# A change to a kernel

A Trainium2 kernel in raw Bass. Each change is traced through the code before it is run; then its result is given, and at the end why.

## The inputs

From the reference program:

~~~python
D_MODEL = 1024
BATCH = 1
SEQ = 1024
DEPTH = 1
CHUNK = 64
N_MEM = 256
RMS_EPS = 1e-6
ATT_HEADS = 16
ATT_KV_HEADS = 2
ATT_HEAD_DIM = 64
ATT_GROUP = ATT_HEADS // ATT_KV_HEADS
ATT_DIM = ATT_HEADS * ATT_HEAD_DIM
KV_DIM = ATT_KV_HEADS * ATT_HEAD_DIM
ATT_WINDOW = 128
WIN_CHUNKS = ATT_WINDOW // CHUNK
BAND = WIN_CHUNKS * CHUNK
NEG_INF = -1e30
RWKV_HEAD = 64
RWKV_HEADS = D_MODEL // RWKV_HEAD
RWKV_DIM = RWKV_HEADS * RWKV_HEAD
LORA_W = 64
LORA_A = 64
LORA_G = 128
RWKV_SHIFT_SIZES = (RWKV_DIM, RWKV_DIM, RWKV_DIM, LORA_W, LORA_A, LORA_G)
RWKV_SHIFT_DIM = 3 * RWKV_DIM + LORA_W + LORA_A + LORA_G
GN_EPS = 64e-5
IN_SIZES = (ATT_DIM, KV_DIM, KV_DIM, RWKV_SHIFT_DIM, D_MODEL, D_MODEL)
D_IN = ATT_DIM + 2 * KV_DIM + RWKV_SHIFT_DIM + 2 * D_MODEL
X_HEADS = 4
X_HEAD_DIM = D_MODEL // X_HEADS
D_FF = 2816
kernel_name = 'hybrid_swa_sinks_rwkv7_macaron_block'
~~~

The reference program's inputs, by name, type and shape:

~~~text
x: float32 [1, 1024, 1024]
mem: float32 [1, 256, 1024]
ffn1_norm: float32 [1, 1024]
ffn1_w_gate: float32 [1, 1024, 2816]
ffn1_w_up: float32 [1, 1024, 2816]
ffn1_w_down: float32 [1, 2816, 1024]
mix_norm: float32 [1, 1024]
w_in: float32 [1, 1024, 6656]
attn_sinks: float32 [1, 16]
rwkv_mu: float32 [1, 3328]
rwkv_w0: float32 [1, 1024]
rwkv_w2: float32 [1, 64, 1024]
rwkv_a0: float32 [1, 1024]
rwkv_a2: float32 [1, 64, 1024]
rwkv_g2: float32 [1, 128, 1024]
rwkv_k_k: float32 [1, 1024]
rwkv_k_a: float32 [1, 1024]
rwkv_r_k: float32 [1, 16, 64]
rwkv_ln_w: float32 [1, 1024]
rwkv_ln_b: float32 [1, 1024]
w_out: float32 [1, 1024, 1024]
cross_norm: float32 [1, 1024]
mem_norm: float32 [1, 1024]
w_cq: float32 [1, 1024, 1024]
w_ckv: float32 [1, 1024, 2048]
w_co: float32 [1, 1024, 1024]
ffn2_norm: float32 [1, 1024]
ffn2_w_gate: float32 [1, 1024, 2816]
ffn2_w_up: float32 [1, 1024, 2816]
ffn2_w_down: float32 [1, 2816, 1024]
final_norm: float32 [1024]
~~~

## The kernel

This version passes the check below. Parts that the changes do not touch are left out, as marked.

~~~python
import concourse.bass as bass
from concourse import mybir
from contextlib import ExitStack
import numpy as np
F32 = mybir.dt.float32
F32R = mybir.dt.float32r
ACT = mybir.ActivationFunctionType
ALU = mybir.AluOpType
AX = mybir.AxisListType
# ... lines 10 to 16 stand in the diff
HALF = 512
NF = 2816 // P
CH = 64
NC = HALF // CH
PAIRS = 8
NMEM = 256
MT = NMEM // P
# ... lines 24 to 26 left out
LEVELS = [2, 4, 8, 16, 32]
# ... lines 28 to 32 left out
        "gb": 5632}
def constants():
    row, col = np.arange(P)[:, None], np.arange(P)[None, :]
    i, j = row % CH, np.arange(CH)[None, :]
# ... lines 37 to 43 stand in the diff
    parts["join1"] = joins(1, i, j)
    parts["base_upto"] = np.concatenate([joins(1, j, i), i <= j], 1)
# ... lines 46 to 52 stand in the diff
        at += a.shape[1]
    return np.concatenate([np.asarray(a, np.float32) for a in parts.values()], 1), where
def build(nc, d, out, x_spill, m_spill, h_spill, a_spill):
    table, where = constants()
    ctx = ExitStack()
    with ctx:
        def sem(name):
            return ctx.enter_context(nc.semaphore(name))
        BASE = BASE_WORDS
        arena = ctx.enter_context(nc.sbuf_tensor("arena", [P, BASE], F32))
        opened = []
        work = [None]
        bank = ctx.enter_context(nc.psum_tensor("bank", [P, 8, 512], F32))
# ... lines 66 to 92 left out
        def open_work(scope):
            work[0] = scope.enter_context(nc.sbuf_tensor(f"work{len(opened)}", [P, SBUF_WORDS - BASE], F32))
            opened.append(1)
        def c(name):
            at, n = where[name]
            return cst[:, at:at + n]
# ... lines 99 to 138 left out
        class Norm:
# ... lines 140 to 204 left out
            def dve(self, dve, squared_before=False, ready=None):
# ... lines 206 to 209 left out
                V.tensor_scalar(sums_in[:, 0:nb], bank[:, 6, 0:2 * nb].rearrange("p (a b) -> p a b", b=2), 1.0 / D,
                                RMS_EPS, ALU.mult, ALU.add).then_inc(self.averaged, 1)
# ... lines 212 to 216 left out
                for kt in range(KT):
# ... lines 218 to 221 left out
                    V.scalar_tensor_tensor(out=self.sq[kt % 2] if self.parts else self.dst[:, kt],
                                           in0=self.src[:, kt], scalar=gain(self.name, kt), in1=factor,
                                           op0=ALU.mult, op1=ALU.mult).then_inc(self.done, 1)
# ... lines 225 to 238 left out
        def ffn(done, w_gate, w_up, w_down, norm_name):
# ... lines 240 to 244 left out
            def sem(name):
                own.append(scope.enter_context(nc.semaphore(f"{name}{done}")))
                return own[-1]
            def two_parts(name, *dims):
                return [scope.enter_context(nc.sbuf_tensor(f"{name}_{part}{done}", [P, *dims], F32R))
                        for part in ("high", "low")]
            work[0] = scope.enter_context(nc.sbuf_tensor(f"ffn_work{done}", [P, raw_words + 2 * T // 2 + post_words],
# ... lines 252 to 278 left out
            def flat(t):
                return t.rearrange("p a b -> p (a b)")
# ... lines 281 to 303 left out
            with nc.Block() as block:
                @block.sync
                def _(sp):
# ... lines 307 to 319 left out
                    for i in range(4):
                        sp.dma_start(x_spill[:, 2 * i * T:2 * (i + 1) * T], flat(xT[:, 2 * i:2 * i + 2])).then_inc(
# ... lines 322 to 324 left out
                    for g in range(GROUPS):
# ... lines 326 to 330 left out
                        elif g + 2 == GROUPS:
# ... lines 332 to 334 left out
                            sp.dma_start(flat(xT), x_spill[:, :]).then_inc(s_back, 16)
# ... lines 336 to 421 left out
                def _(act):
                    A = nc.scalar.activation
# ... lines 424 to 450 left out
                    def round_input(k):
                        for kt in range(KT // 2):
# ... lines 453 to 458 left out
                            A(h[0][:, k, kt], input_at[k][:, kt], ACT.Copy).then_inc(s_bhigh, 1)
                    def copy(g, m, e):
# ... lines 461 to 463 left out
                        A(post[2 * m + e], bank[:, A_BANK[e], :], ACT.Copy).then_inc(s_copied, 1)
                    def silu(g, m):
# ... lines 466 to 472 left out
                        A(dst, src, ACT.Silu).then_inc(s_silu, 1)
# ... lines 474 to 518 left out
                def _(dve):
# ... lines 520 to 548 left out
                    def add(g, m):
                        first, bk, k = {0: (0, C_BANK, 1), 1: (4, B_BANK, 3), 2: (2, B_BANK, 6)}[m]
                        for e in range(2):
                            dve.wait_ge(s_prod, products_done(PRODUCTS * g + k, e))
                            dve.wait_ge(s_copied, 6 * g + {0: 0, 1: 4, 2: 2}[m] + e + 1)
                            V.tensor_tensor(post[first + e], bank[:, bk[e], :], post[first + e],
                                            ALU.add).then_inc(s_added, 1)
# ... lines 556 to 609 left out
                    def add_down(n):
                        if n == 0:
                            dve.wait_ge(s_back, 16)
                        for o in range(KT):
                            xs = xT[:, o, n * HALF:(n + 1) * HALF]
                            dve.wait_ge(s_down, KT * n + o + 1)
                            V.scalar_tensor_tensor(out=xs, in0=bank[:, BANK_OF[o], :], scalar=0.5, in1=xs,
                                                   op0=ALU.mult, op1=ALU.add).then_inc(s_out, 1)
# ... lines 618 to 657 left out
        def shared():
# ... lines 659 to 675 left out
            with nc.Block() as block:
# ... lines 677 to 737 left out
                def _(act):
                    def round_panel(j):
# ... lines 740 to 742 left out
                        nc.scalar.activation(pw[0][:, j % 2], panel[j % 3], ACT.Copy).then_inc(s_phigh, 1)
# ... lines 744 to 748 left out
                    for j in range(5):
# ... lines 750 to 753 left out
                        nc.scalar.activation(dst[j], bank[:, b:b + 2, :].rearrange("p a b -> p (a b)"),
                                             ACT.Copy).then_inc(s_stored, 1)
# ... lines 756 to 760 left out
                def _(dve):
                    nrm.dve(dve)
                    dve.wait_ge(s_pad, 3)
                    for j, dst in enumerate([uT, ugT]):
                        dve.wait_ge(s_stored, 4 + j)
                        nc.vector.tensor_sub(diff[:], raw[:, j, 0:T], raw[:, j, 1:T + 1]).then_inc(s_mix, 1)
                        dve.wait_ge(s_mix, 2 * j + 1)
                        nc.vector.scalar_tensor_tensor(out=dst[:], in0=diff[:], scalar=par_u[:, j:j + 1],
                                                       in1=raw[:, j, 1:T + 1], op0=ALU.mult,
                                                       op1=ALU.add).then_inc(s_mix, 1)
# ... lines 771 to 777 left out
                    nc.vector.tensor_scalar(ugT[:], ugT[:], 0.5, 0.5, ALU.mult, ALU.add).then_inc(s_u, 1)
# ... lines 779 to 781 left out
        def mixer():
            own = ExitStack()
            a = Space(xT.rearrange("p a b -> p (a b)"))
            a2 = Space(own.enter_context(nc.sbuf_tensor("mix_work", [P, free_words], F32)))
            ITER = 2 * PAIRS
# ... lines 787 to 790 left out
            prob, prob_t = a(NC, P), a(NC, P)
            base, before = ([a(NC, P) for _ in range(2)] for _ in range(2))
            assert a.at == KT * T
            scaled = a2(NC, 2, CH)
            g_out, oa, bonus = ([a2(HALF) for _ in range(2)] for _ in range(3))
            ar = [a2(NC, 3, CH) for _ in range(2)]
            zraw, zsave = a2(3, HALF + 1), a2(3, PAIRS)
            q_t, ga_t, gb_t = a2(HALF), a2(HALF), a2(HALF)
            lora = a2(2, P)
            km, rm, vm, kp = a2(HALF), a2(HALF), a2(HALF), a2(HALF)
            mixed = [km, rm, vm]
            ld, cum, pin = a2(HALF), a2(HALF), a2(HALF)
            kk, av, t1, t2, g_raw = a2(HALF), a2(HALF), a2(HALF), a2(HALF), a2(HALF)
            b_tok, k_tok, v_tok = ([a2(NC, CH) for _ in range(2)] for _ in range(3))
            state = a2(PAIRS, 2, CH)
            p1, sa = a2(CH), a2(CH)
            y_sb, yc, ysq = a2(HALF), a2(HALF), a2(HALF)
# ... lines 808 to 814 stand in the diff
            b_ch, k_ch = scaled[:, :, 0, :], scaled[:, :, 1, :]
            xt = [t[:, :, 0:CH] for t in base]
            def by_chunk(t):
                return t.rearrange("p (a b) -> p a b", a=NC)
# ... lines 819 to 825 stand in the diff
                if name not in sems:
                    sems[name] = own.enter_context(nc.semaphore(name))
                return sems[name]
            def hs(t, e):
                return t[e * CH:(e + 1) * CH]
            def over_chunks(m, n=NC):
                return m.unsqueeze(1).broadcast_to([m.shape[0], n, m.shape[1]])
            def two(bk):
                return bank[:, bk:bk + 2, :].rearrange("p a (c b) -> p (a c) b", b=P)
            def one(bk):
                return bank[:, bk, :].rearrange("p (c b) -> p c b", b=CH)
            def four(bk):
# ... lines 838 to 846 stand in the diff
            s_raw = [sem(f"mix_panel_loaded{j}") for j in range(2)]
            s_lora = sem("lora_panels_loaded")
            s_zero = sem("mix_zeroed")
            s_half = [sem(f"second_half_loaded{kt}") for kt in range(KT)]
# ... lines 851 to 853 left out
            def col(unit):
                return COLS[PROJ[unit % NP]] + (unit // NP % PAIRS) * P
            with nc.Block() as block:
                @block.sync
                def _(sp):
# ... lines 859 to 865 left out
                    def load_lora(i):
# ... lines 867 to 870 left out
                        sp.dma_start(lora[CH:P, 0, :], d["a2"][:, at:at + P]).then_inc(s_lora, 16)
                        sp.dma_start(lora[:, 1, :], d["g2"][:, at:at + P]).then_inc(s_lora, 16)
                    def write_merged(b):
                        sp.wait_ge(S("merged_ready"), b + 1)
                        at = b % PAIRS * T + b // PAIRS * HALF
                        sp.dma_start(m_spill[:, at:at + HALF], mrg[b % 2][:]).then_inc(s_mw[b % 2], 16)
                    def load_second_half():
                        sp.wait_ge(S("proj_ready"), NP * PAIRS)
                        for kt in range(KT):
                            for w in range(2):
                                sp.dma_start(hA[w][:, kt].bitcast(F32),
                                             h_spill[w, :, kt * HALF:(kt + 1) * HALF]).then_inc(s_half[kt], 16)
# ... lines 883 to 897 left out
                    for j in range(2):
                        sp.wait_ge(s_mw[j], 16 * PAIRS)
                @block.gpsimd
                def _(pool):
                    G = nc.gpsimd
# ... lines 903 to 910 left out
                    def prepare(i):
                        p, live, out = i % PAIRS, i < ITER, i > 1
                        if live:
                            pool.wait_ge(S("proj_stored"), NP * i + 3)
                            if i < PAIRS:
                                G.tensor_copy(zsave[:, :, p:p + 1], zraw[:, :, HALF:HALF + 1]).then_inc(
                                    S("edge_copied"), 1)
                            else:
                                G.tensor_copy(zraw[:, :, 0:1], zsave[:, :, p:p + 1]).then_inc(S("edge_copied"), 1)
# ... lines 920 to 924 left out
                            for j in range(3):
                                G.tensor_tensor(mixed[j][:], zraw[:, j, 0:HALF], zraw[:, j, 1:1 + HALF],
                                                ALU.subtract).then_inc(S("diff_ready"), 1)
                            pool.wait_ge(S("cum_ready"), i + 1)
                            G.tensor_tensor(pex[:], cum[:], ld[:], ALU.subtract).then_inc(
                                S("cum_before_ready"), 1)
                        next_panel(i, 0)
                        if live:
                            pool.wait_ge(S("kk_sums_stored"), i + 1)
                            G.tensor_tensor(root[:], root_in[:], minus_half[:], ALU.pow).then_inc(
                                S("kk_rooted"), 1)
                            pool.wait_ge(S("den_ready"), i + 1)
                            G.tensor_tensor(prob[:], prob[:], den.unsqueeze(2).broadcast_to([P, NC, P]),
                                            ALU.mult).then_inc(S("probs_ready"), 1)
                        next_panel(i, 1)
# ... lines 940 to 946 stand in the diff
                            pool.wait_ge(S("var_stored"), i - 1)
                            G.tensor_tensor(root[:], root_in[:], minus_half[:], ALU.pow).then_inc(
                                S("var_rooted"), 1)
# ... lines 950 to 952 left out
                    def solve(i):
                        pool.wait_ge(S("x_copied"), i + 1)
                        G.tensor_tensor(x_st[:], x_st[:], over_chunks(c("join1")), ALU.mult).then_inc(
                            S("x_joined"), 1)
# ... lines 957 to 962 stand in the diff
                    for unit in range(NP + 2):
                        subtract_panel(unit)
                    for i in range(ITER + 2):
                        prepare(i)
                        if i < ITER:
                            solve(i)
                @block.tensor
                def _(pe):
                    mm = nc.tensor.matmul
                    def heads(out, lhs, rhs, start=True, stop=True):
                        for e in range(2):
                            last = mm(hs(out, e), hs(lhs, e), hs(rhs, e), start=start, stop=stop)
                        return last
# ... lines 976 to 988 left out
                    def prepare(i):
                        live, out, more = i < ITER, i > 1, i + 1 < ITER
# ... lines 991 to 993 left out
                        def seen(name, k=1, j=1):
                            pe.wait_ge(S(name), i * k + j)
# ... lines 996 to 1007 left out
                        if more:
                            if i > 0:
                                pe.wait_ge(S("xt_added"), 10 * i)
                            project(first)
                        if out:
                            seen_out("y_stored")
                            seen_out("state_ready", NC, NC)
                            mm(bank[:, C, :], c("centre"), y_sb[:], start=True, stop=True).then_inc(
# ... lines 1016 to 1067 left out
                    def solve(i):
                        b, live, back = i - 1, i < ITER, 0 < i <= ITER
                        pb = b % PAIRS
                        cur, old = ar[i % 2], ar[b % 2]
                        base_old, before_old, xt_old = base[b % 2], before[b % 2], xt[b % 2]
                        b_old, k_old, v_old = b_tok[b % 2], k_tok[b % 2], v_tok[b % 2]
                        xt_new = xt[i % 2]
                        def seen(name, k=1, j=1):
                            pe.wait_ge(S(name), i * k + j)
                        def seen_back(name, k=1, j=1):
                            pe.wait_ge(S(name), b * k + j)
# ... lines 1079 to 1086 left out
                        def by_heads(bk, lhs, rhs, chunks):
                            for m, n in enumerate(chunks):
                                last = heads(one(bk)[:, m, :], lhs(n), rhs(n))
                            return last
                        def to_other(out, lhs, rhs):
                            for e in range(2):
                                last = mm(hs(out, 1 - e), hs(lhs, e), hs(rhs, e), start=True, stop=True)
                            return last
                        def score_slot(s):
                            every = range(NC)
                            if s == 0:
                                seen("rows_ready", 4, 4)
                                seen("oa_ready")
                                for n in every:
                                    heads(one(F0)[:, n, :], cur[:, n, 0, :], b_ch[:, n, :])
                                    last = to_other(one(F3)[:, n, :], cur[:, n, 0, :], b_ch[:, n, :])
                                last.then_inc(S("n_ready"), 1)
                            elif s == 1:
                                scores(F1, b_ch, 0).then_inc(S("b_scores_ready"), 1)
                            elif s == 2:
# ... lines 1107 to 1113 stand in the diff
                                         every).then_inc(S("b_tok_ready"), 1)
                            elif s == 4:
                                seen("x_copied")
                                scores(F3, k_ch, 0).then_inc(S("k_scores_ready"), 1)
                            elif s == 5:
# ... lines 1119 to 1124 stand in the diff
                                seen("base_stored", 2, 1)
                                by_heads(F1, lambda n: k_ch[:, n, :], lambda n: cur[:, n, 2, :],
                                         every).then_inc(S("k_tok_ready"), 1)
                        def level_slot(n, k, beside=None):
                            q = k % 2
                            chunks = range(4 * q, 4 * q + 4)
                            if k < 2:
                                if n == 0:
                                    seen("xt0_ready", 2, q + 1)
                                    if q == 0:
                                        seen("base_stored", 2, 2)
# ... lines 1136 to 1144 stand in the diff
                                        chain_step(*beside, m - 1)
                            else:
                                seen("z_stored", 10, 2 * n + 1 + q)
                                if n == 0:
                                    seen("x0_ready")
                                    if q == 0:
                                        seen("before_stored", 2, 2)
                                        seen("v_tok_stored")
                                    else:
                                        seen("b_tok_stored")
                                        seen("k_tok_stored")
                                else:
                                    seen("x_added", 8, 2 * n - 1 + q)
                                for m, at in enumerate(chunks):
                                    grown = to_other(one(TB[q])[:, m, :], x_st[:, at, :], z_st[:, at, :])
                                    if m == 3:
                                        grown.then_inc(S("xt_grown"), 1)
                                    if n < 4:
                                        last = heads(one(XB[q])[:, m, :], z_st[:, at, :], x_st[:, at, :])
                                if n < 4:
                                    last.then_inc(S("x_grown"), 1)
                        def outputs(n, part=None):
                            y = one(Y)[:, n, :]
                            if part in (None, 0):
                                heads(y, v_old[:, n, :], before_old[:, n, CH:P], stop=False)
                            if part in (None, 1):
                                heads(y, state[:, pb, n % 2, :], old[:, n, 1, :], start=False, stop=False)
                                heads(y, sa, base_old[:, n, CH:P], start=False).then_inc(S("y_ready"), 1)
                        def chain_step(n, k, part=None):
                            if k == 0:
                                if part in (None, 0):
                                    seen_back("state_ready", NC, n)
                                    heads(bank[:, C, 0:CH], before_old[:, n, 0:CH], v_old[:, n, :], stop=False)
                                    heads(bank[:, C, 0:CH], old[:, n, 0, :], state[:, pb, n % 2, :],
                                          start=False).then_inc(S("p1_ready"), 1)
                                if n > 0 and part != 0:
                                    outputs(n - 1, part and part - 1)
                            elif k == 1:
                                if part in (None, 0):
                                    seen_back("p1_stored", NC, n + 1)
                                    heads(bank[:, C, CH:2 * CH], xt_old[:, n, :], p1).then_inc(S("sa_ready"), 1)
                            else:
                                if part in (None, 0):
# ... lines 1188 to 1193 stand in the diff
                            seen_back("xt_added", 10, 10)
                            if i > 1:
# ... lines 1196 to 1202 stand in the diff
                                level_slot(*quarter(s), beside=step)
                                continue
                            elif live:
                                level_slot(*quarter(s))
                            if step:
                                chain_step(*step)
                        if back:
                            outputs(NC - 1)
# ... lines 1211 to 1213 left out
                    for i in range(ITER + 2):
                        prepare(i)
                        if i <= ITER:
                            solve(i)
                @block.scalar
                def _(act):
                    A = nc.scalar.activation
                    def round_panel(unit):
                        if unit < UNITS:
# ... lines 1223 to 1225 left out
                            A(pw[0][:, unit % 2], raw[unit % 2], ACT.Copy).then_inc(S("panel_high"), 1)
# ... lines 1227 to 1243 left out
                    def prepare(i):
                        live, out = i < ITER, i > 1
                        p = i % PAIRS
                        def seen(name, k=1, j=1):
                            act.wait_ge(S(name), i * k + j)
# ... lines 1249 to 1254 left out
                        if out:
                            seen_out("y_ready", NC, NC)
                            A(y_sb[:], bank[:, Y, :], ACT.Copy).then_inc(S("y_stored"), 1)
                        if live:
# ... lines 1259 to 1264 left out
                            A(ld[:], ld[:], ACT.Copy, bias=C_DECAY, scale=C_DECAY).then_inc(S("ld_ready"), 1)
                            seen("mixed", 3, 1)
                            A(t1[:], km[:], ACT.Square, scale=par_of("k_k", p)).then_inc(S("kk_squared"), 1)
                            A(kk[:], km[:], ACT.Copy, scale=par_of("k_k", p)).then_inc(S("kk_unscaled"), 1)
                            seen("att_shifted")
                            A(flat(prob), flat(prob), ACT.Exp).then_inc(S("att_exp_done"), 1)
                            A(es[:], mx[:], ACT.Exp, bias=par_of("sink", p), scale=-1.0).then_inc(
                                S("att_exp_done"), 1)
                            seen("cum_ready")
                            A(pin[:], cum[:], ACT.Exp).then_inc(S("decay_ready"), 1)
                        next_unit(0)
                        if live:
                            seen("cum_before_ready")
                            A(pinv[:], cum[:], ACT.Exp, scale=-1.0).then_inc(S("decay_ready"), 1)
                            A(pex[:], pex[:], ACT.Exp).then_inc(S("exclusive_ready"), 1)
                        if out:
                            seen_out("centred")
                            A(ysq[:], bank[:, C, :], ACT.Square).then_inc(S("yc_squared"), 1)
                            A(yc[:], bank[:, C, :], ACT.Copy).then_inc(S("yc_stored"), 1)
                        if live:
                            seen("lora_ready", 2, 2)
                            A(g_raw[:], bank[:, F0, :], ACT.Copy, scale=0.5).then_inc(S("g_stored"), 1)
                        next_unit(1)
                        next_unit(2)
                        if live:
                            seen("probs_transposed")
                            A(flat(prob_t), flat(bank[:, F2:F2 + 2, :]), ACT.Copy, scale=0.5).then_inc(
                                S("prob_t_stored"), 1)
                        next_unit(3)
                        if live:
                            seen("bonus_used")
                            A(bonus[i % 2][:], bonus[i % 2][:], ACT.Identity, bias=par_of("ln_b", p),
                              scale=1.0).then_inc(S("bonus_ready_ln"), 1)
                        next_unit(4)
# ... lines 1299 to 1304 stand in the diff
                            act.wait_ge(S(name), b * NC + n + 1)
# ... lines 1306 to 1311 stand in the diff
                                A(flat(b_tok[i % 2]), bank[:, P1, :], ACT.Copy).then_inc(S("b_tok_stored"), 1)
                            elif live and s == 6:
                                seen("v_tok_ready")
                                A(flat(v_tok[i % 2]), bank[:, F0, :], ACT.Copy).then_inc(S("v_tok_stored"), 1)
# ... lines 1316 to 1329 stand in the diff
                    round_panel(1)
                    for unit in range(NP):
                        store(unit)
                        round_panel(unit + 2)
                    for i in range(ITER + 2):
                        prepare(i)
                        if i <= ITER:
                            solve(i)
                @block.vector
                def _(dve):
# ... lines 1340 to 1345 left out
                    def after(step):
                        dve.wait_ge(S("dve_step"), step)
                    def prepare(i):
                        live, out = i < ITER, i > 1
                        p, b2 = i % PAIRS, i - 2
                        cur = ar[i % 2]
                        def seen(name, k=1, j=1):
                            dve.wait_ge(S(name), i * k + j)
                        def seen_out(name, k=1, j=1):
                            dve.wait_ge(S(name), b2 * k + j)
                        def mix(j, mu):
                            seen("diff_ready", 3, j + 1)
                            V.scalar_tensor_tensor(out=mixed[j][:], in0=mixed[j][:], scalar=par_of(mu, p),
                                                   in1=zraw[:, j, 1:1 + HALF], op0=ALU.mult,
                                                   op1=ALU.add).then_inc(S("mixed"), 1)
                        def store_var():
                            seen_out("var_ready")
                            V.tensor_scalar(root_in[:], bank[:, Y, 0:8].rearrange("p (a b) -> p a b", a=4),
                                            1.0 / CH, GN_EPS, ALU.mult, ALU.add).then_inc(S("var_stored"), 1)
                        if live:
# ... lines 1366 to 1382 left out
                            V.tensor_tensor_scan(cum[:], c("keep"), ld[:], 0.0, ALU.mult,
                                                 ALU.add).then_inc(S("cum_ready"), 1)
# ... lines 1385 to 1403 left out
                            V.tensor_tensor(k_ch, by_chunk(kp), by_chunk(pinv), ALU.mult).then_inc(
                                S("rows_ready"), 1)
                            seen("kk_rooted")
                            V.tensor_copy(spread, root[:].unsqueeze(3).broadcast_to([P, 4, 2, CH])).then_inc(
                                S("kk_spread"), 1)
                            V.tensor_tensor(cur[:, :, 1, :], by_chunk(rm), by_chunk(pin), ALU.mult).then_inc(
                                S("rows_ready"), 1)
                            V.scalar_tensor_tensor(out=t1[:], in0=rm[:], scalar=par_of("r_k", p), in1=kp[:],
                                                   op0=ALU.mult, op1=ALU.mult).then_inc(S("rk_ready"), 1)
# ... lines 1413 to 1421 left out
                            V.scalar_tensor_tensor(out=cur[:, :, 0, :], in0=by_chunk(kk), scalar=-1.0,
                                                   in1=by_chunk(pex), op0=ALU.mult, op1=ALU.mult).then_inc(
                                                       S("rows_ready"), 1)
                            after(made)
                            V.scalar_tensor_tensor(out=b_ch, in0=by_chunk(t2), scalar=0.5, in1=by_chunk(pinv),
                                                   op0=ALU.mult, op1=ALU.mult).then_inc(S("rows_ready"), 1)
                        if out:
# ... lines 1429 to 1431 left out
                            V.tensor_copy(spread, root[:].unsqueeze(3).broadcast_to([P, 4, 2, CH])).then_inc(
                                S("var_spread"), 1)
                        if out:
                            pb = b2 % PAIRS
# ... lines 1436 to 1440 left out
                            made = mark(V.scalar_tensor_tensor(out=yc[:], in0=yc[:], scalar=par_of("ln_w", pb),
                                                               in1=bonus[b2 % 2][:], op0=ALU.mult, op1=ALU.add))
# ... lines 1443 to 1448 left out
                        if live:
# ... lines 1450 to 1452 left out
                            V.scalar_tensor_tensor(out=oa[i % 2][:], in0=ga_t[:], scalar=1.0, in1=bank[:, F0, :],
                                                   op0=ALU.add, op1=ALU.mult).then_inc(S("oa_ready"), 1)
                            dve.wait_ge(S("proj_stored"), NP * i + 6)
                            seen("g_stored")
                            V.scalar_tensor_tensor(out=g_out[i % 2][:], in0=gb_t[:], scalar=1.0, in1=g_raw[:],
                                                   op0=ALU.add, op1=ALU.mult).then_inc(S("g_gated"), 1)
                            seen("bonus_ready")
# ... lines 1460 to 1472 stand in the diff
                            seen("b_scores_ready", 2, q + 1)
                            V.tensor_tensor(part(base_new, q), four((F1, F2)[q]), over_chunks(c("base_upto"), 4),
                                            ALU.mult).then_inc(S("base_stored"), 1)
                            seen("base_stored", 2, q + 1)
                            V.tensor_tensor(part(xt_new, q), part(xt_new, q), over_chunks(c("stack_ident"), 4),
                                            ALU.add).then_inc(S("xt0_ready"), 1)
                        def store_before(q):
# ... lines 1480 to 1526 stand in the diff
                    V.memset(state[:], 0.0).then_inc(s_zero, 1)
                    dve.wait_ge(s_zero, 3)
                    dve.wait_ge(S("halves_ready"), 3)
                    for i in range(ITER + 2):
                        prepare(i)
                        if i <= ITER:
# ... lines 1533 to 1581 left out
        def cross():
# ... lines 1583 to 1585 left out
            work[0] = scope.enter_context(nc.sbuf_tensor("cross_work", [P, f32_words], F32))
            def two_parts(name, *dims):
                return [scope.enter_context(nc.sbuf_tensor(f"{name}_{part}", [P, *dims], F32R))
# ... lines 1589 to 1602 left out
            prob, prob_t = rc(8, NMEM), rc(MT, T)
# ... lines 1604 to 1614 left out
            def flat(t):
                return t.rearrange("p a b -> p (a b)")
            def load(sp, slot, view):
                sp.dma_start(raw[slot][:], view).then_inc(s_pan[slot], 16)
            def round_high(act, slot, k, pair):
# ... lines 1620 to 1622 left out
                nc.scalar.activation(pw[0][:, slot], raw[slot][:], ACT.Copy).then_inc(s_whigh, 1)
# ... lines 1624 to 1627 left out
            def round_source(act, n, kt):
                nc.scalar.activation(src[0][:, kt], oT[:, kt], ACT.Copy).then_inc(s_shigh, 1)
# ... lines 1630 to 1635 left out
            with nc.Block() as block:
                @block.sync
                def _(sp):
# ... lines 1639 to 1643 left out
                    for j in range(2):
                        load(sp, j, w_out[:, :, j * P:(j + 1) * P])
                        sp.dma_start(flat(oT[:, 4 * j:4 * j + 4, :]),
                                     m_spill[:, 4 * j * T:4 * (j + 1) * T]).then_inc(s_merged[j], 16)
# ... lines 1648 to 1650 left out
                    sp.dma_start(flat(xT), x_spill[:, :]).then_inc(s_x, 16)
# ... lines 1652 to 1685 left out
                def _(act):
# ... lines 1687 to 1689 left out
                    for j in range(16):
# ... lines 1691 to 1698 left out
                        if j < 8:
                            nc.scalar.activation(kT[:, j, :], src_bank, ACT.Copy).then_inc(s_kvs, 1)
                        else:
                            nc.scalar.activation(v_all[:, :, (j - 8) * P:(j - 7) * P],
                                                 src_bank.rearrange("p (a b) -> p a b", b=P),
                                                 ACT.Copy).then_inc(s_kvs, 1)
                @block.vector
                def _(dve):
                    for g in range(4):
                        dve.wait_ge(s_tr, g + 1)
                        nc.vector.tensor_copy(flat(memT[:, 2 * g:2 * g + 2, :]), bank[:, g, :]).then_inc(s_ev, 1)
                    nm.dve(dve)
                    nm.wait(dve)
            def project(done, w):
                k0 = 16 * done
                with nc.Block() as block:
# ... lines 1715 to 1756 left out
                    def _(dve):
                        if not done:
                            dve.wait_ge(s_x, 16)
                        for o in range(KT):
                            dve.wait_ge(s_ready, k0 + o + 1)
                            nc.vector.tensor_tensor(xT[:, o, :], flat(bank[:, 2 * (o % 4):2 * (o % 4) + 2, :]),
                                                    xT[:, o, :], ALU.add).then_inc(s_padd, 1)
# ... lines 1764 to 1774 left out
            with nc.Block() as block:
# ... lines 1776 to 1843 left out
                def _(act):
                    A = nc.scalar.activation
                    def store_q(i, t):
                        act.wait_ge(s_ready, i * 2 + (KT + t + 1))
                        A(qh[:, t, :], flat(bank[:, 4 + 2 * t:6 + 2 * t, :]), ACT.Copy).then_inc(s_qs, 1)
                    def head(i, last_head):
                        A(vh[:], v_all[:, :, ds(i * NMEM, NMEM)], ACT.Copy).then_inc(s_vs, 1)
                        act.wait_ge(s_sh, i + 1)
                        A(flat(prob), flat(prob), ACT.Exp, scale=1.0 / 16).then_inc(s_exp, 1)
# ... lines 1853 to 1861 left out
                        for m in range(MT):
                            act.wait_ge(s_pt, i * 2 + (m + 1))
                            A(prob_t[:, m, :], flat(bank[:, 2 * m:2 * m + 2, :]), ACT.Copy).then_inc(s_pts, 1)
# ... lines 1865 to 1875 left out
                def _(dve):
# ... lines 1877 to 1879 left out
                    with dve.Fori(0, XH) as i:
                        step = [0]
# ... lines 1882 to 1939 left out
~~~

## The check

Each version is built for the chip and then run in the instruction-level simulator with its race detector on. The run must end, and the outputs must be finite and agree with the reference within bounds. A version can fail by a data race, a semaphore race, a deadlock, NaN or inf, wrong values, a read of memory that it has not written, or a refusal by the build. The simulator fills memory that was never written with NaN and refuses most reads of bytes that still belong to an earlier tile.

## Change 1, to the kernel above

~~~diff
--- before.py
+++ after.py
@@ -10,7 +10,7 @@
 ds = bass.ds
 P = 128
 SBUF_WORDS = 53200
-BASE_WORDS = 10180
+BASE_WORDS = 10116
 D = 1024
 KT = D // P
 T = 1024
@@ -37,7 +37,6 @@
     parts = {"ident": row == col, "stack_ident": i == j, "bd_ones": row // CH == col // CH,
              "ones": np.ones((P, 2)), "dist": np.abs(i + CH - col),
              "neg_slope": -2.0 ** (-8.0 * (2 * np.arange(PAIRS)[None, :] + row // CH + 1) / 16),
-             "col_before_row": j < i,
              "keep": np.ones((P, 1)) * (np.arange(HALF)[None, :] % CH != 0)}
     def joins(m, a, b):
         return (a // (2 * m) == b // (2 * m)) & ((a // m) % 2 == 1) & ((b // m) % 2 == 0)
@@ -46,7 +45,7 @@
     parts["before_upto"] = np.concatenate([i < j, i <= j], 1)
     parts["centre"] = (row == col) - (row // CH == col // CH) / CH
     for m in LEVELS:
-        parts[f"join{m}T"] = joins(m, j, i)
+        parts[f"join{m}"] = joins(m, i, j)
     where, at = {}, 0
     for name, a in parts.items():
         where[name] = (at, a.shape[1])
@@ -808,7 +807,6 @@
             mrg = [a2(HALF) for _ in range(2)]
             alibi = a2(P)
             mx, es, den = a2(NC), a2(NC), a2(NC)
-            pend = [a2(NC) for _ in range(2)]
             root_in, root, minus_half = a2(4, 2), a2(4, 2), a2(4, 2)
             half = a2(3, PAIRS)
             spread = a2(4, 2, CH)
@@ -819,7 +817,8 @@
             def flat(t):
                 return t.rearrange("p a b -> p (a b)")
             work = flat(prob)
-            n_st, z_st, x_st = by_chunk(work[:, 0:HALF]), by_chunk(work[:, HALF:T]), by_chunk(flat(prob_t)[:, 0:HALF])
+            x_st, z_st = by_chunk(flat(prob_t)[:, 0:HALF]), by_chunk(work[:, HALF:T])
+            n_st, n_raw = [by_chunk(work[:, 0:HALF]), by_chunk(flat(prob_t)[:, HALF:T])], by_chunk(t2)
             pex, pinv = ld, cum
             sems = {}
             def S(name):
@@ -838,9 +837,8 @@
                 return bank[:, bk, :].rearrange("p (c b) -> p c b", b=P)
             P0, P1, F0, F1, F2, F3, C, Y = range(8)
             ZB, TB, XB = (F2, F3), (P0, P1), (F0, F1)
-            SCORES, FIRST_CHAIN = 8, 4
+            SCORES, CHAIN = 8, 3 * NC
             SLOTS = SCORES + 4 * len(LEVELS)
-            assert SLOTS == FIRST_CHAIN + 3 * NC
             TERMS = 3 * KT
             def quarter(s):
                 return divmod(s - SCORES, 4)
@@ -940,7 +938,6 @@
                         if live:
                             pool.wait_ge(S("decay_ready"), 2 * i + 1)
                             ends = by_chunk(pin)[:, :, CH - 1:CH]
-                            G.tensor_copy(pend[i % 2].unsqueeze(2), ends).then_inc(S("ends_ready"), 1)
                             G.tensor_tensor(ar[i % 2][:, :, 2, :], over_chunks(c("stack_ident")),
                                             ends.broadcast_to([P, NC, CH]), ALU.mult).then_inc(S("ends_ready"), 1)
                         if out:
@@ -957,6 +954,12 @@
                         pool.wait_ge(S("x_joined"), i + 1)
                         G.tensor_tensor(x_st[:], x_st[:], over_chunks(c("stack_ident")), ALU.add).then_inc(
                             S("x0_ready"), 1)
+                        pool.wait_ge(S("n_copied"), i + 1)
+                        for n in range(1, len(LEVELS)):
+                            if n > 1:
+                                pool.wait_ge(S("z_ready"), 10 * i + 2 * n - 2)
+                            G.tensor_tensor(n_st[n % 2][:], n_raw, over_chunks(c(f"join{LEVELS[n]}")),
+                                            ALU.mult).then_inc(S("n_masked"), 1)
                     G.memset(zraw[:, :, 0:1], 0.0).then_inc(s_zero, 1)
                     G.memset(minus_half[:], -0.5).then_inc(s_zero, 1)
                     pool.wait_ge(s_zero, 3)
@@ -1107,7 +1110,7 @@
                                 seen("bonus_used")
                                 scores(F2, b_ch, 1).then_inc(S("b_scores_ready"), 1)
                             elif s == 3:
-                                seen("ends_ready", 2, 2)
+                                seen("ends_ready")
                                 if i + 1 < ITER:
                                     pe.wait_ge(S("proj_stored"), NP * (i + 2))
                                 by_heads(P1, lambda n: b_ch[:, n, :], lambda n: cur[:, n, 2, :],
@@ -1119,6 +1122,7 @@
                                 scores(P0, k_ch, 1).then_inc(S("k_scores_ready"), 1)
                             elif s == 6:
                                 seen("n_stored")
+                                seen("n_copied")
                                 by_heads(F0, lambda n: vm[:, n * CH:(n + 1) * CH], lambda n: c("stack_ident"),
                                          every).then_inc(S("v_tok_ready"), 1)
                             else:
@@ -1136,9 +1140,10 @@
                                     else:
                                         seen("before_stored", 2, 1)
                                 else:
+                                    seen("n_masked", 4, n)
                                     seen("xt_added", 10, 2 * n - 1 + q)
                                 for m, at in enumerate(chunks):
-                                    last = to_other(one(ZB[q])[:, m, :], n_st[:, at, :], xt_new[:, at, :])
+                                    last = to_other(one(ZB[q])[:, m, :], n_st[n % 2][:, at, :], xt_new[:, at, :])
                                     if m == 3:
                                         last.then_inc(S("z_ready"), 1)
                                     if beside and m > 0:
@@ -1188,6 +1193,8 @@
                                     seen_back("sa_stored", NC, n + 1)
                                     heads(bank[:, C, 2 * CH:3 * CH], k_old[:, n, :], v_old[:, n, :], stop=False)
                                 if part in (None, 1):
+                                    heads(bank[:, C, 2 * CH:3 * CH], old[:, n, 2, :], state[:, pb, n % 2, :],
+                                          start=False, stop=False)
                                     heads(bank[:, C, 2 * CH:3 * CH], b_old[:, n, :], sa, start=False).then_inc(
                                         S("state_sum_ready"), 1)
                         if back:
@@ -1196,7 +1203,7 @@
                                 pe.wait_ge(S("yc_stored"), i - 1)
                                 pe.wait_ge(S("merged_ready"), i - 1)
                         for s in range(SLOTS):
-                            step = divmod(s - FIRST_CHAIN, 3) if back and s >= FIRST_CHAIN else None
+                            step = divmod(s, 3) if back and s < CHAIN else None
                             if live and s < SCORES:
                                 score_slot(s)
                             elif live and quarter(s)[1] < 2:
@@ -1299,6 +1306,7 @@
                         next_unit(5)
                     def solve(i):
                         b, live, back = i - 1, i < ITER, 0 < i <= ITER
+                        pb = b % PAIRS
                         def seen(name):
                             act.wait_ge(S(name), i + 1)
                         def seen_back(name, n):
@@ -1306,6 +1314,8 @@
                         if live:
                             seen("n_ready")
                             A(flat(x_st), bank[:, F3, :], ACT.Copy).then_inc(S("x_copied"), 1)
+                            seen("n_stored")
+                            A(flat(n_raw), bank[:, F0, :], ACT.Copy).then_inc(S("n_copied"), 1)
                         for s in range(SLOTS):
                             if live and s == 3:
                                 seen("b_tok_ready")
@@ -1316,14 +1326,22 @@
                             elif live and s == 7:
                                 seen("k_tok_ready")
                                 A(flat(k_tok[i % 2]), bank[:, F1, :], ACT.Copy).then_inc(S("k_tok_stored"), 1)
-                            if back and s >= FIRST_CHAIN:
-                                n, k = divmod(s - FIRST_CHAIN, 3)
+                            if back and s < CHAIN:
+                                n, k = divmod(s, 3)
                                 if k == 0:
                                     seen_back("p1_ready", n)
                                     A(p1[:], bank[:, C, 0:CH], ACT.Copy).then_inc(S("p1_stored"), 1)
                                 elif k == 1:
                                     seen_back("sa_ready", n)
                                     A(sa[:], bank[:, C, CH:2 * CH], ACT.Copy).then_inc(S("sa_stored"), 1)
+                                else:
+                                    seen_back("state_sum_ready", n)
+                                    A(state[:, pb, (n + 1) % 2, :], bank[:, C, 2 * CH:3 * CH],
+                                      ACT.Copy).then_inc(S("state_ready"), 1)
+                            if live and s >= SCORES and quarter(s)[1] < 2:
+                                n, q = quarter(s)
+                                act.wait_ge(S("z_ready"), 10 * i + 2 * n + 1 + q)
+                                A(z_st[:, 4 * q:4 * q + 4], one(ZB[q])[:, 0:4], ACT.Copy).then_inc(S("z_stored"), 1)
                     act.wait_ge(s_zero, 3)
                     act.wait_ge(S("halves_ready"), 3)
                     round_panel(0)
@@ -1460,13 +1478,10 @@
                             V.tensor_tensor(bonus[i % 2][:], bank[:, F2, :], vm[:], ALU.mult).then_inc(
                                 S("bonus_used"), 1)
                     def solve(i):
-                        b, live, back = i - 1, i < ITER, 0 < i <= ITER
-                        pb = b % PAIRS
+                        live = i < ITER
                         base_new, before_new, xt_new = base[i % 2], before[i % 2], xt[i % 2]
                         def seen(name, k=1, j=1):
                             dve.wait_ge(S(name), i * k + j)
-                        def seen_back(name, k=1, j=1):
-                            dve.wait_ge(S(name), b * k + j)
                         def part(t, q):
                             return t[:, 4 * q:4 * q + 4]
                         def store_base(q):
@@ -1480,47 +1495,34 @@
                             seen("k_scores_ready", 2, q + 1)
                             V.tensor_tensor(part(before_new, q), four((F3, P0)[q]), over_chunks(c("before_upto"), 4),
                                             ALU.mult).then_inc(S("before_stored"), 1)
-                        def level_slot(n, k):
-                            q = k % 2
-                            if k < 2:
-                                seen("z_ready", 10, 2 * n + 1 + q)
-                                V.tensor_tensor(part(z_st, q), one(ZB[q])[:, 0:4], over_chunks(c(f"join{LEVELS[n]}T"), 4),
-                                                ALU.mult).then_inc(S("z_stored"), 1)
+                        def level_slot(n, q):
+                            def columns(t, odd):
+                                return t.rearrange("p c (b two m) -> p c b two m", two=2, m=LEVELS[n])[:, :, :, odd]
+                            seen("xt_grown", 10, 2 * n + 1 + q)
+                            if n > 0:
+                                seen("xt_added", 10, 2 * n - 1 + q)
                             else:
-                                seen("xt_grown", 10, 2 * n + 1 + q)
+                                seen("xt0_ready", 2, q + 1)
+                            xt_q, x_q = columns(part(xt_new, q), 1), columns(part(x_st, q), 0)
+                            V.tensor_tensor(xt_q, columns(one(TB[q])[:, 0:4], 1), xt_q, ALU.add).then_inc(
+                                S("xt_added"), 1)
+                            if n < 4:
+                                seen("x_grown", 8, 2 * n + 1 + q)
                                 if n > 0:
-                                    seen("xt_added", 10, 2 * n - 1 + q)
-                                else:
-                                    seen("xt0_ready", 2, q + 1)
-                                V.tensor_tensor(part(xt_new, q), one(TB[q])[:, 0:4], part(xt_new, q),
-                                                ALU.add).then_inc(S("xt_added"), 1)
-                                if n < 4:
-                                    seen("x_grown", 8, 2 * n + 1 + q)
-                                    if n > 0:
-                                        seen("x_added", 8, 2 * n - 1 + q)
-                                    V.tensor_tensor(part(x_st, q), one(XB[q])[:, 0:4], part(x_st, q),
-                                                    ALU.add).then_inc(S("x_added"), 1)
-                        for s in range(SLOTS):
-                            if live:
-                                if s == 0:
-                                    seen("n_ready")
-                                    V.tensor_tensor(n_st[:], one(F0), over_chunks(c("col_before_row")),
-                                                    ALU.mult).then_inc(S("n_stored"), 1)
-                                elif s in (1, 2):
-                                    store_base(s - 1)
-                                elif s in (4, 5):
-                                    store_before(s - 4)
-                                elif s >= SCORES:
-                                    level_slot(*quarter(s))
-                            if back and s >= FIRST_CHAIN:
-                                n, k = divmod(s - FIRST_CHAIN, 3)
-                                if k == 2:
-                                    seen_back("state_sum_ready", NC, n + 1)
-                                    seen_back("state_ready", NC, n)
-                                    V.scalar_tensor_tensor(out=state[:, pb, (n + 1) % 2, :], in0=state[:, pb, n % 2, :],
-                                                           scalar=pend[b % 2][:, n:n + 1],
-                                                           in1=bank[:, C, 2 * CH:3 * CH], op0=ALU.mult,
-                                                           op1=ALU.add).then_inc(S("state_ready"), 1)
+                                    seen("x_added", 8, 2 * n - 1 + q)
+                                V.tensor_tensor(x_q, columns(one(XB[q])[:, 0:4], 0), x_q, ALU.add).then_inc(
+                                    S("x_added"), 1)
+                        if live:
+                            seen("n_ready")
+                            V.tensor_tensor(n_st[0][:], one(F0), over_chunks(c("join2")), ALU.mult).then_inc(
+                                S("n_stored"), 1)
+                            for q in range(2):
+                                store_base(q)
+                            for q in range(2):
+                                store_before(q)
+                            for n in range(len(LEVELS)):
+                                for q in range(2):
+                                    level_slot(n, q)
                     for j, name in enumerate(("w0", "a0", "k_a")):
                         V.tensor_scalar(half[:, j, :], par[:, PAR.index(name), :], 0.5, None,
                                         ALU.mult).then_inc(S("halves_ready"), 1)
~~~

### Trace

1. Hunks, in order.
   - `BASE_WORDS` falls by 64. Constant `col_before_row` goes, and `join{m}T` becomes `join{m}` with (i, j) arguments.
   - `pend` goes. `n_st` becomes two buffers (`prob` first half, `prob_t` second half), and `n_raw` is `t2` by chunk.
   - `FIRST_CHAIN` becomes `CHAIN` = 24.
   - Pool loses the `pend` copy, so `ends_ready` counts 1 per trip. It gains four masked writes (`n_masked`).
   - PE waits change in slots 3 and 6 and at levels n>0. `z` reads `n_st[n % 2]`, `chain_step` gains a matmul into bank C, and the chain runs in slots 0 to 23.
   - ScalarE gains the copy to `n_raw` (bank F0), the state write (bank C) and the `z_st` copies (F2, F3).
   - VectorE loses the z mask and the state update. Its level adds touch half the columns.

2. Space and names. `col_before_row` was 64 columns wide, and each join is still [128,1] against [1,64], giving 64. So 10180 - 64 = 10116 matches. `t2` is `a2(HALF)`, defined before `by_chunk(t2)`. `mix_work` loses 16 words of demand. No key collides, since `LEVELS` starts at 2 and `join1` is separate. Uses of removed names in omitted lines cannot be checked.

3. Is the mask move the same arithmetic? Old z[r,c] = sum over i of N[i,r]·XT[i,c], then kept for r in an even block and c in the odd block of the same pair. XT is block diagonal at size m, so only i in c's block counts. Masking N with `joins(m, i, j)` keeps i odd and r even in the same pair, and XT then confines c to i's block. The sets are identical. At n=0, m=2, XT is `join1` transposed plus identity, which is block diagonal at size 2. Values agree.

4. Do half-column adds drop anything? X^T z has rows even and columns odd, so `columns(..., 1)` of `xt` takes all nonzeros. z^T X has columns even, so `columns(..., 0)` of `x_st` takes all. For m=2 the shape is [128,4,16,2]; for m=32 it is [128,4,1,32]. That is three free dims, steps 128/2m/1 for `xt` inside `base`. Each add has one PSUM input, and input and output in SBUF coincide exactly. The Trainium skill describes `tensor_tensor` as having three 3-D patterns and an operand as a start with step/count pairs apart from the channel count. Three free dims fit that.

5. Pool masks. `n_copied` is awaited at i+1. n=1 writes `n_st[1]`; n=2 writes `n_st[0]` after `z_ready` 10i+2 (both level-0 halves); n=3 waits 10i+4 (level 1 used buffer 1); n=4 waits 10i+6 (level 2 used buffer 0). PE awaits `4i+n`; four increments a trip make that exact. Could `n_st[1]` overwrite live `prob_t`? PE waits `oa_ready` before the `n_ready` matmuls, and `n_copied` follows `n_ready`. On the next trip `prob_t` is rewritten after `probs_transposed`, behind the level-3 reads in PE order. Matmuls complete in program order by the Trainium skill's TensorE page. Closed.

6. `t2` as `n_raw`. ScalarE waits `n_stored`, a VectorE instruction after all of VectorE's `prepare(i)`, so the `b_ch` read of `t2` is finished. At the far end, VectorE leaves `solve(i)` only after `xt_grown` 10i+10, which needs `z_stored`, `z_ready` and `n_masked` 4i+4, hence the last Pool read. ScalarE leaves after `z_ready` 10i+10, equally late. Hidden Pool uses of `t2` are not printed.

7. Bank F0: VectorE reads it for `n_stored`, then ScalarE for `n_copied`. PE overwrites it in slot 6 after `seen("n_copied")`. The two readers never overlap. The raw copy is unmasked but finite products times 0 give 0, as the former mask did.

8. Banks F2/F3 are now read by ScalarE. The level n+1 write waits `xt_added` 10i+2n+1+q, which comes from `xt_grown`, which waited `z_stored` of that half. `z_st` itself is rewritten after the next `z_ready`, later in PE order than the previous level's reads.

9. Chain on bank C. In step (n,2), `k_old` starts the group, diag(ends)·state is added, then `b_old`·sa. `old[:, n, 2, :]` is `stack_ident` times `ends`, so its transpose times state is the former per-partition scale. State n was awaited at (n,0). ScalarE reads C after `state_sum_ready`; PE next writes C after `state_ready` 8b+n+1. The state write goes to slot (n+1)%2, whose last reader `outputs(n-1)` precedes that sum in PE order. `outputs(7)` reads slot 1 while n=7 writes slot 0.

10. Does row 2 of `ar` live long enough? It is newly read in `solve(i)` up to slot 23. Pool rewrites it in `prepare(i+1)` after `decay_ready` 2(i+1)+1, which ScalarE raises after its own `solve(i)`, where it awaited all eight `state_sum_ready`. Closed.

11. Removed with VectorE's state update: its waits on `state_sum_ready` and `state_ready`. They had protected `ar` rows 0 and 1 from `prepare(i+1)`. Now `xt_grown` 10i+10, slot 27, covers chain slots 0 to 23. The late `outputs(7)` read of row 1 is covered by `pin`, produced after ScalarE's wait for `y_ready`. For i=16 no live write follows.

12. Moving the chain earlier: waits on `xt_added` 10b+10, `yc_stored` and `merged_ready` stand before the slot loop. Tokens of trip b were awaited at level 0 of `solve(b)`. Slots 0 to 7 use P and F banks, the chain C and Y.

13. Deadlock? PE slot 0 gives p1; ScalarE s=0 stores it; slot 1 gives sa; slot 2 gives the sum; s=2 stores state; slot 3 reads it. Slot 8, step (2,2): sa was stored at s=7, the sum comes at m=2 and `z_ready` at m=3; ScalarE takes the state, then z. Slot 9 needs state 3, slot 10 needs `z_stored` 10i+1; both exist. At s=23 step (7,2) ends, and slots 24 and 25 have `beside` None. Pool blocks until `z_ready` 10i+6, but PE level 2 needs only masks already made. VectorE follows the level order. No cycle.

14. Counts: `ends_ready` i+1 matches one increment; `state_ready` (8) and `z_stored` (10) each now have ScalarE as only incrementer. A further `ends_ready` wait in omitted lines would be invisible.

15. Weighing: no printed fault remains. The riskiest access is Pool's read of `n_raw` in `t2` against the next trip's writer; `seen("n_masked", 4, n)` feeding `xt_grown` closes it. Column views and unseen users of `t2` are the residual risk. The forecast is a pass.

Verdict before the run: it passes the check (chance of passing: 85 in 100).

### Result

The version passed the check. It also gave the right result on a Trainium2 chip.

## Why change 1 passed

A near version failed with a data race:

~~~text
PsumBankConflict: PSUM bank conflict (core 0): Activation READ(bank) and the earlier DVE READ(bank) both use PSUM bank 2, partitions 0-31, and nothing orders them: the earlier instruction is DVE instruction #345 and engine Activation is only synchronized with DVE instructions through #344.
Prior Instruction I-22057 : DVE TensorTensor wait:S[n_ready]>=1 out=[dt.float32@arena_set+3972:[[10116, 128], [1, 512]]] in=[dt.float32@bank_set+1024:[[4096, 128], [1, 512]], dt.float32@arena_set+1418:[[10116, 128], [0, 8], [1, 64]]] op=AluOpType.mult  update:S[n_stored]++1
[cut]
~~~

From that version to this one (the hunks that bear on the fault; 2 others are left out):

~~~diff
--- before.py
+++ after.py
@@ -1315,4 +1315,5 @@
                             seen("n_ready")
                             A(flat(x_st), bank[:, F3, :], ACT.Copy).then_inc(S("x_copied"), 1)
+                            seen("n_stored")
                             A(flat(n_raw), bank[:, F0, :], ACT.Copy).then_inc(S("n_copied"), 1)
                         for s in range(SLOTS):
~~~

The tightest place is bank F0 straight after `n_ready`. `P0, P1, F0, F1, F2, F3, C, Y = range(8)` makes F0 bank 2. VectorE reads it under `seen("n_ready")` to write `n_st[0]`. ScalarE now reads the same bank into `n_raw`. Only ScalarE's `seen("n_stored")` before `A(flat(n_raw), bank[:, F0, :], ACT.Copy)` puts the second read after the first.

The near version lacks that line. Its message names DVE #345, a TensorTensor reading bank 2 that waits on `n_ready` and updates `n_stored`, and finds Activation synchronized with DVE only through #344. The Activation instruction is cut off; it is likely the `n_raw` copy, since that line follows `seen("n_ready")` and reads F0.

The deciding rule is that two engines on one bank and quadrant must be ordered even when both only read. It stands in the message and in the Trainium skill's PSUM page, which reports ScalarE-read against VectorE-read raising `PSUM_COLLISION` on trn2, mostly with wrong data. The near version on a chip: not run.

The far side of F0 is held by `seen("n_copied")` before PE's slot 6 matmuls.

The trace in hindsight. The forecast was right. Step 7 decided it, with step 6: ScalarE "waits `n_stored`", so on F0 "The two readers never overlap", which is the exact conflict of the near version. Step 7 states the order without quoting the wait or saying that two reads can collide. The recounts hold: bank 2, `z_ready` waits at 10i+2, 10i+4 and 10i+6, `n_masked` 4i+4, slot 27 for `xt_grown` 10i+10, and step (2,2) in slot 8. Step 15 placed the greatest risk on Pool's read of `t2`; the run shows the ScalarE read of F0 to be the delicate one. The doubts over left-out uses of `t2`, the removed names, further `ends_ready` waits (steps 2, 6, 14) and the column views of step 4 are settled for this kernel by the pass in the check and on the chip.

To carry over. When a change adds a ScalarE read of a PSUM bank that VectorE already reads under the same producer semaphore, check that one read is ordered after the other, as here by a wait for the other's completion semaphore, because on trn2 two reads of one bank and quadrant collide as well.
